# A change to a kernel

A Trainium2 kernel in raw Bass. Each change is traced through the code before it is run; then its result is given, and at the end why.

## The inputs

From the reference program:

~~~python
D_MODEL = 2048
BATCH = 1
SEQ = 256
DEPTH = 1
CHUNK = 64
HG_HEADS = 8
HG_DK = 128
HG_DV = 128
HG_WIDTH = HG_HEADS * HG_DV
AT_HEADS = 16
AT_DH = 64
AT_WIDTH = AT_HEADS * AT_DH
LEFT_CHUNKS = 8
BAND = (LEFT_CHUNKS + 1) * CHUNK
REL_CLIP = 256
N_REL = 2 * REL_CLIP + 1
D_FF = 4 * D_MODEL
N_BRANCH = 2
EPS = 1e-6
D_IN = 4 * HG_WIDTH + 3 * AT_WIDTH + N_BRANCH * D_MODEL
SPLIT_POINTS = (HG_WIDTH, 2 * HG_WIDTH, 3 * HG_WIDTH, 4 * HG_WIDTH,
                4 * HG_WIDTH + AT_WIDTH, 4 * HG_WIDTH + 2 * AT_WIDTH, 4 * HG_WIDTH + 3 * AT_WIDTH)
GRID_W = 64
GM_GROUPS = 8
GM_HEAD = 128
GM_WIDTH = GM_GROUPS * GM_HEAD
CHUNK_2 = 128
NA_HEADS = 16
NA_HEAD_DIM = 64
NA_WIDTH = NA_HEADS * NA_HEAD_DIM
NA_KR = 8
NA_KC = 16
IN_COLS = 2 * GM_WIDTH + 3 * NA_WIDTH + N_BRANCH * D_MODEL
D_FF_2 = 5504
CONV_W = 3
RMS_EPS = 1e-6
LN_EPS = 1e-5
NEG_INF = -1e30
_drawn_inputs = setup_inputs
def setup_inputs(seed=0):
    out = dict(first_inputs(seed))
    for name, value in second_inputs(seed + 1).items():
        if name != "x":
            out[name + "_2"] = value
    return out
def setup_inputs(seed=0):
    import zlib
    import numpy as np
    out = dict(_drawn_inputs(seed))
    spreads = {}
    factors = {'hg_norm_w': 6.794,
     'rel_bias': 5.947,
     'norm_mix_w': 4.459,
     'gm_ln_b_2': 8.0,
     'conv_b_2': 8.0,
     'norm_mlp_w': 8.0}
    for name, (base, spread) in spreads.items():
        noise = np.random.default_rng([zlib.crc32(name.encode()), seed]).standard_normal(out[name].shape)
        drawn = base * np.exp(spread * noise) if base else spread * noise
        out[name] = __import__('jax').numpy.asarray(drawn.astype(out[name].dtype))
    for name, factor in factors.items():
        out[name] = (out[name] * factor).astype(out[name].dtype)
    return out
~~~

## The kernel

This version passes the check below. Parts that the changes do not touch are left out, as marked.

~~~python
from contextlib import ExitStack
import concourse.bass as bass
import numpy as np
from concourse import mybir
F32 = mybir.dt.float32
F32R = mybir.dt.float32r
BF16 = mybir.dt.bfloat16
ALU = mybir.AluOpType
ACT = mybir.ActivationFunctionType
AX_X = mybir.AxisListType.X
ds = bass.ds
P = 128
T = 256
NT = T // P
D = 2048
KD = D // P
# ... lines 17 to 24 left out
MASKED = -3.0e38
RMS_EPS = 1e-6
LN_EPS = 1e-5
NREL_COLS = 384
# ... lines 29 to 34 left out
class Phase:
    def __init__(self, name, before, iters, blocks, tiles, crosses, shapes=None):
# ... lines 37 to 50 left out
    def cross(self, i, c):
        return self.cbase + self.crosses * i + c
# ... lines 53 to 97 left out
    out, before = {}, None
    for name, iters, blocks, tiles, crosses, shapes in plan:
        before = out[name] = Phase(name, before, iters, blocks, tiles, crosses, shapes)
# ... lines 101 to 111 left out
):
    ph = phases()
    last_phase = ph["ffn2last"]
    with ExitStack() as ctx:
# ... lines 116 to 127 left out
        G = sb("G", [P, 2 * KD, T])
# ... lines 129 to 138 left out
        work = sb("work", [P, 9, T + 2])
        cross = sb("cross", [P, 2, T])
        rs = sb("rs", [P, T])
# ... lines 142 to 146 left out
        AT = sb("AT", [P, 3, P])
# ... lines 148 to 152 left out
        bias = sb("bias", [P, 2, NREL_COLS])
# ... lines 154 to 158 left out
        eps_rms, eps_ln, hgw = small[:, 0:1], small[:, 1:2], small[:, 2:3]
        lbc, omlb, fm2 = small[:, 8:16], small[:, 16:24], small[:, 24:40]
        lbt = small[:, 40:64]
        def wk(n):
            return work[:, n, 0:T]
# ... lines 164 to 181 left out
        hi_done, lo_ready, w_used = sem("hi_done"), sem("lo_ready"), sem("w_used")
        acc_free, cross_ready = sem("acc_free"), sem("cross_ready")
# ... lines 184 to 191 left out
        def S(name):
            if name not in names:
                names[name] = sem(name)
            return names[name]
# ... lines 196 to 198 left out
        def _(sp):
# ... lines 200 to 210 left out
            def side(name, i, b):
                if name == "heads1" and b == 6:
                    offset = i * (2 * N_REL) + 1
                    sp.wait_ge(S("scores_read1"), i * 2)
                    sp.dma_start(bias[:, :, :], bass.AP(tensor=rel_bias.tensor, offset=offset,
                                                        ap=[[1, P], [N_REL, 2], [1, NREL_COLS]])).then_inc(S("bias1_in"), 16)
# ... lines 217 to 244 left out
        def _(pe):
# ... lines 246 to 267 left out
            def bank_free(p, i, t):
                pe.wait_ge(acc_free, p.tile(i, t) - 1 + TILE_CREDIT)
            def rms_sum(source=0, dst=psS):
                nc.tensor.matmul(dst[:, 0:T], ones[:, :], sqacc[:, source, :], start=True, stop=True).then_inc(stat_done, 1)
# ... lines 272 to 284 left out
            def transpose_pair(src, wait_name, full_name, read=None):
                def job(i):
                    if read is not None:
                        pe.wait_ge(S(read), i + 1)
                    pe.wait_ge(S(wait_name), i + 1)
                    for a in range(NT):
                        done = nc.tensor.transpose(psT[:, a * P:(a + 1) * P], src[:, a * P:(a + 1) * P], ident[:, :])
                    done.then_inc(S(full_name), 1)
                return job
            def decays(k):
                a, h = divmod(k, 2)
                def job(i):
                    if k == 0:
                        pe.wait_ge(S("lg_lo_ready"), i + 1)
                    else:
                        pe.wait_ge(S("decay_exp"), i * 4 + k)
                    rhs = sums[:, 4 * h + a:4 * h + a + 4, :]
                    nc.tensor.matmul(psE[:, :], lg_hi[:, a, :], rhs, start=True, stop=False)
                    nc.tensor.matmul(psE[:, :], lg_lo[:, a, :], rhs, start=False, stop=True).then_inc(S("decay_full"), 1)
                return job
            def pair_products(k):
                a, h = divmod(k, 2)
                def job(i):
                    pe.wait_ge(S("qE_ready"), i * 4 + k + 1)
                    pe.wait_ge(S("kE_ready"), i * 4 + k + 1)
                    if k:
                        pe.wait_ge(S("psA_read"), i * 4 + k)
                    for l in range(4):
                        if (k, l) in ((0, 0), (3, 3)):
                            lhsT, rhs = wk(1)[:, a * P:(a + 1) * P], wk(2)[:, a * P:(a + 1) * P]
                        else:
                            lhsT, rhs = HS[:, 2, l, :], HS[:, 1, l, :]
                        done = nc.tensor.matmul(psA[:, l * P:(l + 1) * P], lhsT, rhs, start=True, stop=True)
                    done.then_inc(S("pairs_full"), 1)
                return job
            def tile_pairs(i):
                pe.wait_ge(S("psA_read"), i * 4 + 4)
                nc.tensor.matmul(psA[:, 0:P], kTop[:, :], HS[:, 1, 3, :], start=True, stop=True).then_inc(S("top_full"), 1)
            def scan_out(i):
                pe.wait_ge(S("AT_ready"), i + 1)
                pe.wait_ge(S("top_copied"), i + 1)
                pe.wait_ge(S("v_ready"), i + 1)
# ... lines 327 to 329 left out
            def scan_rms(i):
# ... lines 331 to 345 left out
            def prob_transposes(h, x):
                parts = [(0, 0), (0, 1), (1, 1)] if x == 1 else [(0, 0), (0, 1), (1, 0), (1, 1)]
                def job(i):
                    pe.wait_ge(S(f"probs_ready{x}"), i * 2 + 2)
                    pe.wait_ge(S(f"av_ready{x}") if h == 0 else S(f"pT_ready{x}"), i + 1 if h == 0 else i * 2 + 1)
                    for n, (k, q) in enumerate(parts):
                        done = nc.tensor.transpose(psT[:, n * P:(n + 1) * P], probs[:, q, h, k * P:(k + 1) * P], ident[:, :])
                    done.then_inc(S(f"pT_full{x}"), 1)
                return job
            def attend(h, x):
                def job(i):
                    pe.wait_ge(S(f"pT_ready{x}"), i * 2 + h + 1)
                    dst = psS[64 * h:64 * h + 64, :]
                    nc.tensor.matmul(dst[:, 0:T], av_nat[:, 0, 64 * h:64 * h + 64], pT[:, 0:2, :],
                                     start=True, stop=False, skip_group_check=True)
                    if x == 1:
                        done = nc.tensor.matmul(dst[:, P:T], av_nat[:, 1, 64 * h:64 * h + 64], pT[:, 2, :],
                                                start=False, stop=True, skip_group_check=True)
                    else:
                        done = nc.tensor.matmul(dst[:, 0:T], av_nat[:, 1, 64 * h:64 * h + 64], pT[:, 2:4, :],
                                                start=False, stop=True, skip_group_check=True)
# ... lines 367 to 385 stand in the diff
                    pe.wait_ge(sq_added, KD)
# ... lines 387 to 392 left out
            def branches(name):
# ... lines 394 to 396 left out
                for i in range(p.iters):
                    for b in range(p.blocks):
                        pe.wait_ge(acc_free, p.tile(i, b) - 3 + TILE_CREDIT)
                        if b < 2:
                            pe.wait_ge(acc_free, p.tbase - 1 + b + TILE_CREDIT)
# ... lines 402 to 416 left out
            def ffn_bank_free(p, i, t):
                back = 1 if p.name.endswith("first") and t < 4 else 3
                pe.wait_ge(acc_free, p.tile(i, t) - back + TILE_CREDIT)
            def ffn(name, i, X, A, ready, finish=None, operand=None, sums=0):
                p, tile, waited = ph[name], 0, set()
                for b, s in enumerate(FFN[name]):
# ... lines 423 to 433 left out
                    if s.group not in waited:
                        pe.wait_ge(ready, made(name, i, s.group) + nk)
                        waited.add(s.group)
# ... lines 437 to 459 left out
            for t in range(HEADS):
                pe.wait_ge(S("gv_ready"), t + 1)
                done = nc.tensor.matmul(psT[:, 0:T], ones[:, :], G[:, 24 + t, :], start=t == 0, stop=t == HEADS - 1)
# ... lines 463 to 467 left out
            def mix(i):
                pe.wait_ge(S("vn_ready"), i + 1)
                for n in range(NT):
                    done = nc.tensor.matmul(psA[:, n * P:(n + 1) * P], v_nat[:, n, :],
                                            HS[:, 0:2, :, :].rearrange("p a b c -> p (a b c)")[:, ds(i * P, P)],
                                            start=True, stop=True)
                done.then_inc(S("mix_full"), 1)
            after2 = {
# ... lines 476 to 480 left out
                13: [prob_transposes(0, 2)],
                14: [attend(0, 2), prob_transposes(1, 2)],
                15: [attend(1, 2)],
# ... lines 484 to 503 left out
            pe.wait_ge(S("sqf_added"), KD)
# ... lines 505 to 510 stand in the diff
            act.dma_start(cols[:, :], columns).then_inc(v_in, 16)
            act.dma_start(Gf[:, 4736:4736 + 9 * P], range_sums).then_inc(S("sums_in"), 16)
            act.dma_start(ident[:, :], identity).then_inc(c_in, 16)
            act.dma_start(hgw, hg_norm).then_inc(S("hgw_in"), 16)
            act.dma_start(Gf[:, 5888:5888 + 9 * P], pair_masks).then_inc(S("masks_in"), 16)
            act.dma_start(convc[:, :, :].rearrange("p t j -> p (t j)"), conv_columns).then_inc(S("conv_in"), 16)
            def round_block(p, i, b):
# ... lines 518 to 522 left out
                if p.block(i, c) >= RAW + SLOTS:
                    act.wait_ge(w_used, p.block(i, b) + 1)
                act.activation(w_hi[s][:, 0:n], w_raw[s][:, 0:n], ACT.Copy).then_inc(hi_done, 1)
            def copy_cross(p, i, c, b, bank):
                act.wait_ge(w_used, p.block(i, b) + 1)
                act.activation(cross[:, c % 2, :], bank[:, T:2 * T], ACT.Copy).then_inc(cross_ready, 1)
            def rstd(dst, src, width, eps, tmp, done):
                link(act.activation(tmp, src, ACT.Ln, bias=eps, scale=1.0 / width))
                act.activation(dst, tmp, ACT.Exp, scale=-0.5).then_inc(done, 1)
            p = ph["heads1"]
            act.wait_ge(S("eps_set"), 4)
            act.wait_ge(v_in, 16)
            for j in range(KD):
# ... lines 536 to 538 left out
                    act.wait_ge(sq_added, j - 5)
                act.activation(wk(3 + j % 6), hT[:, j, :], ACT.Square).then_inc(sq_ready, 1)
# ... lines 541 to 546 stand in the diff
                act.wait_ge(S("lb_max"), 1)
                act.activation(lbt[:, 0:16], lbt[:, 0:16], ACT.Exp).then_inc(S("lb_exp"), 1)
            def round_sums():
                act.wait_ge(S("sums_in"), 16)
                link(act.activation(sums[:, :, :].rearrange("p a b -> p (a b)"), Gf[:, 4736:4736 + 9 * P], ACT.Copy))
            def round_masks():
                act.wait_ge(S("masks_in"), 16)
                link(act.activation(masks[:, :, :].rearrange("p a b -> p (a b)"), Gf[:, 5888:5888 + 9 * P], ACT.Copy))
            def sigmoid_of(n, wait_name, done_name, i):
                act.wait_ge(S(wait_name), i + 1)
                act.activation(wk(4), wk(n), ACT.Sigmoid).then_inc(S(done_name), 1)
            def softmax_exp(a, nk, x, i):
                act.wait_ge(S(f"max_ready{x}"), i * 2 + a + 1)
                for h in range(2):
                    ins = act.activation(probs[:, a, h, 0:nk], probs[:, a, h, 0:nk], ACT.Exp,
                                         bias=soft[:, 1, a, h:h + 1], accum_out=soft[:, 2, a, h:h + 1])
                    ins.then_inc(S(f"exp_done{x}"), 1)
            def evac_pT(h, x, i):
                n = 3 if x == 1 else 4
                act.wait_ge(S(f"pT_full{x}"), i * 2 + h + 1)
                if h == 1:
                    act.wait_ge(S(f"attended{x}"), i * 2 + 1)
                act.activation(pT[:, 0:n, :], psT[:, 0:n * P], ACT.Copy).then_inc(S(f"pT_ready{x}"), 1)
            def high_of_attention(x, i, X):
                act.wait_ge(S(f"attended{x}"), i * 2 + 2)
                act.activation(X[:, ds(i + HEADS, 1), 0:T], psS[:, 0:T].rearrange("p (a t) -> p a t", a=1),
                               ACT.Copy).then_inc(S(f"ybh_ready{x}"), 1)
            for i in range(p.iters):
                for b in range(p.blocks):
# ... lines 576 to 581 left out
                        first_stat()
                    if i == 0 and b == 5:
# ... lines 584 to 603 stand in the diff
                            act.wait_ge(S("kE_ready"), i * 4 + k)
                        act.activation(HS[:, 0, :, :], psE[:, :], ACT.Exp).then_inc(S("decay_exp"), 1)
# ... lines 606 to 631 stand in the diff
            def free_cross(p, i, t):
# ... lines 633 to 638 stand in the diff
                        round_block(p, i, b)
                        gate = G[:, ds(gate_of(i, b), 1), :]
                        act.activation(gate, gate, ACT.Sigmoid).then_inc(S(f"gates_ready{x}"), 1)
                        free_cross(p, i, b)
                        copy_cross(p, i, b, b, four_banks[b % 4])
                        for j in mixed_before(b, p.blocks):
                            act.wait_ge(S(f"mz_ready{x}"), i * 8 + j + 1)
                            act.activation(X[:, ds(i * 8 + j, 1), 0:T], work[:, 2 * (j % 2):2 * (j % 2) + 1, 0:T], ACT.Copy)\
                               .then_inc(S(f"mh_ready{x}"), 1)
            def operand_tile(n, X, j, wcol, p, i, t):
                act.wait_ge(acc_free, p.tile(i, t) + 1 + TILE_CREDIT)
                act.wait_ge(sq_added, n)
                act.activation(sqb[:, 0:1, :], hT[:, ds(j, 1), :], ACT.Square).then_inc(sq_ready, 1)
                act.activation(X[:, ds(j, 1), 0:T], hT[:, ds(j, 1), :], ACT.Copy, scale=wcol).then_inc(uh_ready, 1)
            def out_projection(name, X, n0, c0):
                p = ph[name]
                for i in range(p.iters):
                    for b in range(p.blocks):
                        round_block(p, i, b)
                        if b % 2:
                            j = i * 8 + b // 2
# ... lines 660 to 665 stand in the diff
                operand_tile(2 * KD + j, XY, j, fm2[:, j:j + 1], p, 0, j)
                if j:
# ... lines 668 to 670 left out
            def ffn1(name, i):
                p, tile, c = ph[name], 0, 0
                for b, s in enumerate(FFN[name]):
                    round_block(p, i, b)
                    if s.kind == "up" and s.half:
# ... lines 676 to 679 left out
                        act.activation(XU[:, ring_half(s.group, s.t), 0:T], wk(1), ACT.Copy).then_inc(S("act1_hi"), 1)
# ... lines 681 to 683 left out
                    tile += s.half if s.kind == "up" else 1
            ffn1("ffn1first", 0)
# ... lines 686 to 691 stand in the diff
            act.activation(rs1[:, :], rs[:, :], ACT.Exp, scale=-0.5).then_inc(S("rs1_ready"), 1)
# ... lines 693 to 698 stand in the diff
                if b % 2:
                    t = b // 2
# ... lines 701 to 706 stand in the diff
            for i in range(p.iters):
                for b in range(p.blocks):
                    round_block(p, i, b)
# ... lines 710 to 718 stand in the diff
                    if b == 6:
                        act.wait_ge(S("ya_z2"), i + 1)
                        act.activation(XU[:, ds(i, 1), 0:T], work[:, 1:2, 0:T], ACT.Copy).then_inc(S("yah_ready2"), 1)
                    if b == 8:
                        act.wait_ge(S("avT_full2"), i + 1)
                        act.activation(av_nat[:, :, :], psT[:, 0:T], ACT.Copy).then_inc(S("av_ready2"), 1)
                    if b == 7:
                        softmax_exp(0, T, 2, i)
                    if b == 9:
                        softmax_exp(1, T, 2, i)
                    if b == 13:
                        evac_pT(0, 2, i)
                    if b == 14:
                        evac_pT(1, 2, i)
                    if b == 15:
# ... lines 734 to 739 stand in the diff
                act.wait_ge(acc_free, p.tile(0, j) + 1 + TILE_CREDIT)
                if j >= 2:
                    act.wait_ge(S("outT_full"), j - 1)
                act.activation(sqb[:, j % 2, :], hT[:, j, :], ACT.Copy,
# ... lines 744 to 747 left out
            def ffn2(name, i):
                p, tile, c = ph[name], 0, 0
                for b, s in enumerate(FFN[name]):
                    round_block(p, i, b)
                    if b and complete(FFN[name][b - 1]):
# ... lines 753 to 756 left out
                        act.activation(wk(2 + u.value), work[:, u.value, 0:T], ACT.Identity, scale=convc[:, 0, ds(ch, 1)],
                                       bias=convc[:, 3, ds(ch, 1)]).then_inc(S("conv_first"), 1)
                        if u.value == 0:
                            act.wait_ge(S("gate_conv"), n + 1)
                            act.activation(wk(4), wk(2), ACT.Silu).then_inc(S("gate_silu"), 1)
                        else:
                            act.wait_ge(S("act2_z"), n + 1)
                            act.activation(XY[:, ring_half(u.group, u.t), 0:T], wk(5), ACT.Copy).then_inc(S("act2_hi"), 1)
                    if complete(s):
                        free_cross(p, i, tile)
                        copy_cross(p, i, c, b, ffn_bank(name, tile))
                        c += 1
# ... lines 769 to 777 stand in the diff
            link(act.activation(small[:, 4:6], psT[:, 0:NT], ACT.Ln, bias=eps_rms, scale=1.0 / D))
            act.activation(small[:, 6:8], small[:, 4:6], ACT.Exp, scale=-0.5).then_inc(S("out_rstd"), 1)
            act.wait_ge(S("out_rstd"), 1)
            act.wait_ge(S("out_copied"), KD)
            for c in range(2):
                part = Gf[:, D + c * D // 2:D + (c + 1) * D // 2]
                act.activation(part, part, ACT.Copy, scale=small[:, 7:8]).then_inc(S("out_scaled1"), 1)
# ... lines 785 to 791 left out
        def _(pool):
            def add_square(n):
                pool.wait_ge(sq_ready, n + 1)
                nc.gpsimd.tensor_tensor(sqacc[:, 0, :], sqacc[:, 0, :], sqb[:, 0, :], ALU.add).then_inc(sq_added, 1)
# ... lines 796 to 803 left out
            for j in range(KD):
                pool.wait_ge(sq_ready, j + 1)
                nc.gpsimd.tensor_tensor(sqacc[:, 0, :], sqacc[:, 0, :], wk(3 + j % 6), ALU.add).then_inc(sq_added, 1)
                pool.wait_ge(sq_added, j + 1)
# ... lines 808 to 815 stand in the diff
                        else:
                            pool.wait_ge(S("pairs_full"), i * 4 + k)
# ... lines 818 to 832 left out
            for b in range(p.blocks):
                add_square(2 * KD + b)
                pool.wait_ge(sq2_ready, b + 1)
                nc.gpsimd.tensor_tensor(sqacc[:, 1, :], sqacc[:, 1, :], sqb[:, 1, :], ALU.add).then_inc(sq2_added, 1)
# ... lines 837 to 843 left out
            for b in range(p.blocks):
                pool.wait_ge(S("sqf_ready"), b + 1)
                nc.gpsimd.tensor_tensor(sqacc[:, 0, :], sqacc[:, 0, :], wk(6 + b % 2), ALU.add).then_inc(S("sqf_added"), 1)
                pool.wait_ge(S("sqf_added"), b + 1)
        @block.vector
        def _(dve):
            link = Link(dve, dve_step)
            V = nc.vector
            def mark(ins, s, value):
                ins.then_inc(s, 1)
                dve.wait_ge(s, value)
            def low_part(p, i, b):
# ... lines 856 to 860 left out
                V.tensor_tensor(w_lo[s][:, 0:n], w_raw[s][:, 0:n], w_hi[s][:, 0:n].bitcast(F32),
                                ALU.subtract).then_inc(lo_ready, 1)
            def tile_sum(p, i, c, b, t, bank, dst):
                dve.wait_ge(cross_ready, p.cross(i, c) + 1 - RAW // 2)
                mark(V.tensor_tensor(dst, bank[:, 0:T], cross[:, c % 2, :], ALU.add), acc_free,
                     p.tile(i, t) + 1 + TILE_CREDIT)
            def scaled_tile(p, i, c, b, t, bank, dst, s, value):
                tile_sum(p, i, c, b, t, bank, dst)
                mark(V.tensor_tensor(dst, dst, rs[:, :], ALU.mult), s, value)
            for n, (dst, value) in enumerate(((eps_rms, RMS_EPS), (eps_ln, LN_EPS), (small[:, 3:4], 0.0), (small[:, 4:5], 0.0))):
                V.memset(dst, value).then_inc(S("eps_set"), 1)
            for n in range(TILE_CREDIT):
                V.memset(small[:, 5 + n:6 + n], 0.0).then_inc(acc_free, 1)
            dve.wait_ge(S("eps_set"), 4)
            dve.wait_ge(acc_free, TILE_CREDIT)
# ... lines 876 to 878 left out
            mark(V.tensor_tensor(lbt[:, 8:16], cols[:, C_LB + 8:C_LB + 16], lbt[:, 16:24], ALU.subtract), S("lb_max"), 1)
# ... lines 880 to 894 left out
            def lower_bounds():
                dve.wait_ge(S("lb_exp"), 1)
                link(V.tensor_tensor(lbt[:, 16:24], lbt[:, 0:8], lbt[:, 8:16], ALU.add))
                link(V.reciprocal(lbt[:, 16:24], lbt[:, 16:24]))
                link(V.tensor_tensor(lbc, lbt[:, 0:8], lbt[:, 16:24], ALU.mult))
                link(V.tensor_tensor(omlb, lbt[:, 8:16], lbt[:, 16:24], ALU.mult))
            def first_tile(t, bank, dst):
                dve.wait_ge(w_used, 2 * t + 2)
                mark(V.tensor_copy(dst, bank[:, 0:T]), acc_free, t + 1 + TILE_CREDIT)
            def gate_query(i):
                dve.wait_ge(S("hq_sig"), i + 1)
                mark(V.scalar_tensor_tensor(wk(2), wk(2), HG_SCALE, wk(4), ALU.mult, ALU.mult), S("q_ready"), i + 1)
            def forget_gate(i):
                dve.wait_ge(S("hf_sig"), i + 1)
                link(V.tensor_scalar(wk(0), wk(4), omlb[:, ds(i, 1)], lbc[:, ds(i, 1)], ALU.mult, ALU.add))
                mark(V.tensor_scalar(wk(1), wk(0), -1.0, 1.0, ALU.mult, ALU.add), S("g_ready"), i + 1)
            def softmax_front(a, nk, x, i):
                dve.wait_ge(S(f"scores_full{x}"), i * 2 + a + 1)
                for h, bank in enumerate((psS, psX)):
                    c1 = P * a + T - 1
                    rel = bias[:, h, c1:(c1 - nk if c1 >= nk else None):-1]
                    link(V.scalar_tensor_tensor(probs[:, a, h, 0:nk], bank[:, 0:nk], AT_SCALE, rel, ALU.mult, ALU.add))
                mark(V.reduce_max(soft[:, 0, a, :], probs[:, a, :, 0:nk], AX_X), S(f"scores_read{x}"), i * 2 + a + 1)
                mark(V.tensor_scalar(soft[:, 1, a, :], soft[:, 0, a, :], -1.0, None, ALU.mult), S(f"max_ready{x}"), i * 2 + a + 1)
            def softmax_back(a, nk, x, i):
                dve.wait_ge(S(f"exp_done{x}"), i * 4 + 2 * a + 2)
                link(V.reciprocal(soft[:, 3, a, :], soft[:, 2, a, :]))
                link(V.tensor_scalar(probs[:, a, 0, 0:nk], probs[:, a, 0, 0:nk], soft[:, 3, a, 0:1], None, ALU.mult))
                mark(V.tensor_scalar(probs[:, a, 1, 0:nk], probs[:, a, 1, 0:nk], soft[:, 3, a, 1:2], None, ALU.mult),
                     S(f"probs_ready{x}"), i * 2 + a + 1)
            def low_of_attention(x, i, X):
                dve.wait_ge(S(f"ybh_ready{x}"), i + 1)
                mark(V.tensor_tensor(X[:, ds(i + HEADS, 1), T:2 * T], psS[:, 0:T].rearrange("p (a t) -> p a t", a=1),
                                     X[:, ds(i + HEADS, 1), 0:T].bitcast(F32), ALU.subtract), S(f"yb_ready{x}"), i + 1)
            p = ph["heads1"]
            for i in range(p.iters):
                for b in range(p.blocks):
                    if p.block(i, b):
                        low_part(p, i, b)
                    t = b // 2
# ... lines 935 to 976 stand in the diff
                        q = wk(2)[:, (k // 2) * P:(k // 2 + 1) * P].rearrange("p (a t) -> p a t", a=1)
                        if k == 0:
# ... lines 979 to 988 stand in the diff
                        mark(V.tensor_tensor(HS[:, 3, :, :], psA[:, :].rearrange("p (l t) -> p l t", l=4),
                                             masks[:, m0:m0 + 4, :], ALU.mult), S("psA_read"), i * 4 + k + 1)
                        dst = AT[:, 2 * a, :] if h == 0 else wk(8)[:, 0:P]
                        link(V.tensor_reduce(dst, HS[:, 3, :, :].rearrange("p l t -> p t l"), AX_X, ALU.add))
                        if h:
                            ins = V.tensor_tensor(AT[:, 2 * a, :], AT[:, 2 * a, :], wk(8)[:, 0:P], ALU.add)
                            if a:
# ... lines 996 to 1001 stand in the diff
                        scaled_tile(p, i, 6, b, 6, bank, wk(5), S("avz_ready"), i + 1)
# ... lines 1003 to 1015 stand in the diff
                                              rs[:, :].rearrange("p (a t) -> p a t", a=1), ALU.mult)
                        if n == 3:
# ... lines 1018 to 1030 stand in the diff
                        low_of_attention(1, i, XY)
            def branches(name, X):
                p, x = ph[name], name[-1]
                for i in range(p.iters):
                    for b in range(p.blocks):
# ... lines 1036 to 1038 left out
                        z = work[:, at + half:at + half + 1, 0:T]
                        tile_sum(p, i, b, b, b, four_banks[b % 4], wk(at + half))
                        gate = G[:, ds(gate_of(i, b), 1), :]
                        dve.wait_ge(S(f"gates_ready{x}"), i * 16 + b + 1)
                        link(V.tensor_tensor(z, z, gate, ALU.mult))
                        if half:
                            mark(V.tensor_tensor(wk(at), wk(at), wk(at + 1), ALU.add), S(f"mz_ready{x}"), i * 8 + j + 1)
                        for j in mixed_before(b, p.blocks):
                            dve.wait_ge(S(f"mh_ready{x}"), i * 8 + j + 1)
                            mark(V.tensor_tensor(X[:, ds(i * 8 + j, 1), T:2 * T], work[:, 2 * (j % 2):2 * (j % 2) + 1, 0:T],
                                                 X[:, ds(i * 8 + j, 1), 0:T].bitcast(F32), ALU.subtract),
                                 S(f"m_ready{x}"), i * 8 + j + 1)
            def add_to_residual(p, i, b, t, bank, j):
                dve.wait_ge(w_used, p.block(i, b) + 1)
                h = hT[:, ds(j, 1), :]
                link(V.tensor_tensor(h, bank[:, 0:T].rearrange("p (a t) -> p a t", a=1), h, ALU.add))
                mark(V.tensor_tensor(h, bank[:, T:2 * T].rearrange("p (a t) -> p a t", a=1), h, ALU.add), acc_free,
                     p.tile(i, t) + 1 + TILE_CREDIT)
            def low_operand(n, X, j, wcol):
                dve.wait_ge(uh_ready, n + 1)
                mark(V.scalar_tensor_tensor(X[:, ds(j, 1), T:2 * T], hT[:, ds(j, 1), :], wcol,
                                            X[:, ds(j, 1), 0:T].bitcast(F32), ALU.mult, ALU.subtract), x_ready, n + 1)
            def out_projection(name, X, n0, c0):
                p = ph[name]
                for i in range(p.iters):
                    for b in range(p.blocks):
                        low_part(p, i, b)
                        if b % 2:
                            j = i * 8 + b // 2
                            add_to_residual(p, i, b, b // 2, acc[b // 2 % 2], j)
                            low_operand(n0 * KD + j, X, j, cols[:, ds(j + c0, 1)])
# ... lines 1070 to 1072 left out
            def ffn1(name, i):
                p, tile, c = ph[name], 0, 0
                for b, s in enumerate(FFN[name]):
                    low_part(p, i, b)
                    bank = ffn_bank(name, tile)
                    if s.kind == "up" and s.half:
                        tile_sum(p, i, c, b, tile, bank, wk(0))
                        link(V.tensor_tensor(wk(0), wk(0), rs[:, :], ALU.mult))
                        n, at = made(name, i, s.group) + s.t, ring_half(s.group, s.t)
                        mark(V.scalar_tensor_tensor(wk(1), wk(0), 0.0, wk(0), ALU.max, ALU.mult), S("act1_z"), n + 1)
                        dve.wait_ge(S("act1_hi"), n + 1)
                        mark(V.tensor_tensor(XU[:, at, T:2 * T], wk(1), XU[:, at, 0:T].bitcast(F32), ALU.subtract),
# ... lines 1085 to 1099 left out
            mark(V.tensor_tensor(wk(8), wk(8), rs1[:, :], ALU.mult), S("ms2_ready"), 1)
            dve.wait_ge(rs_ready, 3)
            link(V.tensor_tensor(rs[:, :], rs[:, :], rs1[:, :], ALU.mult))
# ... lines 1103 to 1119 left out
            for i in range(p.iters):
                for b in range(p.blocks):
# ... lines 1122 to 1153 left out
                    if b == 9:
                        tile_sum(p, i, 4, b, 4, bank, wk(8))
                        link(V.tensor_tensor(G[:, ds(i * 4, 1), :], work[:, 8:9, 0:T], rs[:, :].rearrange("p (a t) -> p a t", a=1), ALU.mult))
                        softmax_front(1, T, 2, i)
                    if b == 10:
                        softmax_back(1, T, 2, i)
                    if b in (11, 13, 15):
                        n = (b - 9) // 2
                        tile_sum(p, i, 4 + n, b, 4 + n, bank, wk(8))
                        ins = V.tensor_tensor(G[:, ds(i * 4 + n, 1), :], work[:, 8:9, 0:T],
                                              rs[:, :].rearrange("p (a t) -> p a t", a=1), ALU.mult)
                        if n == 3:
                            mark(ins, S("gates_z2"), i + 1)
# ... lines 1167 to 1173 left out
            for val in range(2):
                for edge in (0, T + 1):
                    link(V.memset(work[:, val, edge:edge + 1], 0.0))
            dve.wait_ge(rs_ready, 4)
            def ffn2(name, i):
                p, tile, c = ph[name], 0, 0
                for b, s in enumerate(FFN[name]):
                    low_part(p, i, b)
                    if b and complete(FFN[name][b - 1]):
                        u = FFN[name][b - 1]
                        z, y = work[:, u.value, 1:T + 1], wk(2 + u.value)
# ... lines 1185 to 1187 left out
                        link(V.scalar_tensor_tensor(y, z, convc[:, 1, ds(ch, 1)], y, ALU.mult, ALU.add))
                        ins = V.scalar_tensor_tensor(y, work[:, u.value, 2:T + 2], convc[:, 2, ds(ch, 1)], y, ALU.mult, ALU.add)
                        if u.value == 0:
                            mark(ins, S("gate_conv"), n + 1)
                        else:
                            link(ins)
                            dve.wait_ge(S("gate_silu"), n + 1)
                            mark(V.tensor_tensor(wk(5), wk(4), y, ALU.mult), S("act2_z"), n + 1)
                            dve.wait_ge(S("act2_hi"), n + 1)
                            mark(V.tensor_tensor(XY[:, at, T:2 * T], wk(5), XY[:, at, 0:T].bitcast(F32), ALU.subtract),
                                 S("act2_ready"), n + 1)
                    if complete(s):
                        z = work[:, s.value, 1:T + 1]
                        tile_sum(p, i, c, b, tile, ffn_bank(name, tile), z)
                        mark(V.tensor_tensor(z, z, rs[:, :], ALU.mult), S("conv_z"),
# ... lines 1203 to 1210 left out
            def copy_out(j):
                dve.wait_ge(S("outT_full"), j + 1)
                o = Gf[:, 0:NT * D].rearrange("p (a n) -> p a n", a=NT)[:, :, j * P:(j + 1) * P]
                mark(V.tensor_copy(o, (psE, psA)[j % 2][:, 0:T].rearrange("p (a n) -> p a n", a=NT)), S("out_copied"), j + 1)
# ... lines 1215 to 1225 left out
def weight_block(a, name, i, b):
    def part(w, row, ntiles, col, ncols=P):
        return w[row:row + ntiles * P, col:col + ncols].reshape(ntiles, P, ncols).transpose(1, 0, 2)
# ... lines 1229 to 1235 stand in the diff
        t = b // 2
        starts = [0, 3, 2, 4]
# ... lines 1238 to 1262 left out
def shape_constants():
# ... lines 1264 to 1279 left out
    window = np.where(inside, 0.0, MASKED).astype(np.float32)[:, ::-1]
# ... lines 1281 to 1307 left out
~~~

## The check

Each version is built for the chip and then run in the instruction-level simulator with its race detector on. The run must end, and the outputs must be finite and agree with the reference within bounds. A version can fail by a data race, a semaphore race, a deadlock, NaN or inf, wrong values, a read of memory that it has not written, or a refusal by the build. The simulator fills memory that was never written with NaN and refuses most reads of bytes that still belong to an earlier tile.

## Change 1, to the kernel above

~~~diff
--- before.py
+++ after.py
@@ -367,19 +367,20 @@
                     done.then_inc(S(f"attended{x}"), 1)
                 return job
             after1 = {
-                7: [transpose_pair(wk(0), "lg_ready", "lgT_full")],
-                8: [decays(0)],
+                5: [transpose_pair(wk(0), "lg_ready", "lgT_full")],
+                6: [decays(0)],
+                8: [pair_products(0), decays(1)],
                 9: [transpose_pair(wk(5), "vi_ready", "vT_full")],
-                10: [pair_products(0), decays(1)],
-                12: [pair_products(1), decays(2)],
+                10: [pair_products(1), decays(2)],
+                12: [pair_products(2), decays(3)],
                 13: [scores(0, P, 1)],
-                14: [pair_products(2), decays(3), transpose_pair(wk(5), "avz_ready", "avT_full", "v_ready")],
+                14: [pair_products(3), transpose_pair(wk(5), "avz_ready", "avT_full", "v_ready")],
                 15: [scores(1, T, 1)],
-                16: [pair_products(3)],
-                18: [tile_pairs],
-                19: [scan_out, prob_transposes(0, 1)],
-                20: [attend(0, 1), prob_transposes(1, 1)],
-                21: [scan_rms, attend(1, 1)],
+                17: [tile_pairs],
+                18: [scan_out],
+                19: [prob_transposes(0, 1)],
+                20: [scan_rms, attend(0, 1), prob_transposes(1, 1)],
+                21: [attend(1, 1)],
             }
             def first_sum(i):
                 if i == 0:
@@ -505,6 +506,7 @@
             for a in range(NT):
                 done = nc.tensor.matmul(psT[:, a:a + 1], sqacc[:, 0, a * P:(a + 1) * P], ones[:, 0:1], start=True, stop=True)
             done.then_inc(S("out_sum"), 1)
+        LOG_EXP = "natural_log_exp_and_others"
         @block.scalar
         def _(act):
             link = Link(act, act_step)
@@ -541,6 +543,7 @@
                 act.activation(XU[:, j, 0:T], hT[:, j, :], ACT.Copy, scale=cols[:, C_MIX1 + j:C_MIX1 + j + 1]).then_inc(uh_ready, 1)
                 if j == KD - 3:
                     round_block(p, 0, 0)
+            act.preload_act_table_set(LOG_EXP)
             def first_stat():
                 act.wait_ge(stat_done, 1)
                 rstd(rs[:, :], psS[:, 0:T], D, eps_rms, rs1[:, :], rs_ready)
@@ -584,20 +587,24 @@
                         round_sums()
                     if i == 0 and b == 6:
                         round_masks()
+                    if i and b == 0:
+                        act.preload_act_table(ACT.Sigmoid)
                     if b == (1 if i else 4):
+                        sigmoid_of(0, "hf_z", "hf_sig", i)
+                    if b == (3 if i else 4):
+                        act.wait_ge(S("g_ready"), i + 1)
                         sigmoid_of(2, "hq_z", "hq_sig", i)
-                    if b == (3 if i else 4):
-                        act.wait_ge(S("q_ready"), i + 1)
-                        sigmoid_of(0, "hf_z", "hf_sig", i)
+                        act.preload_act_table(ACT.Ln)
+                        act.activation(wk(0), wk(0), ACT.Ln).then_inc(S("lg_ready"), 1)
+                        act.preload_act_table(ACT.Sigmoid)
                     if b == 5:
-                        act.wait_ge(S("g_ready"), i + 1)
-                        sigmoid_of(3, "hg_z", "hg_sig", i)
-                        act.activation(wk(0), wk(0), ACT.Ln).then_inc(S("lg_ready"), 1)
-                    if b == 7:
                         act.wait_ge(S("lgT_full"), i + 1)
                         act.activation(lg_hi[:, :, :], psT[:, 0:T], ACT.Copy).then_inc(S("lg_hi_ready"), 1)
-                    if b in (8, 10, 12, 14):
-                        k = (b - 8) // 2
+                        act.wait_ge(S("q_ready"), i + 1)
+                        sigmoid_of(3, "hg_z", "hg_sig", i)
+                        act.preload_act_table_set(LOG_EXP)
+                    if b in (6, 8, 10, 12):
+                        k = (b - 6) // 2
                         act.wait_ge(S("decay_full"), i * 4 + k + 1)
                         if k:
                             act.wait_ge(S("qE_ready"), i * 4 + k)
@@ -606,26 +613,27 @@
                     if b == 9:
                         act.wait_ge(S("vT_full"), i + 1)
                         act.activation(v_nat[:, :, :], psT[:, 0:T], ACT.Copy).then_inc(S("v_ready"), 1)
+                    if b == 13:
+                        softmax_exp(0, P, 1, i)
                     if b == 14:
                         act.wait_ge(S("avT_full"), i + 1)
                         act.activation(av_nat[:, :, :], psT[:, 0:T], ACT.Copy).then_inc(S("av_ready1"), 1)
-                    if b == 13:
-                        softmax_exp(0, P, 1, i)
                     if b == 15:
                         softmax_exp(1, T, 1, i)
-                    if b == 18:
+                    if b == 17:
                         act.wait_ge(S("top_full"), i + 1)
                         act.activation(AT[:, 1, :], psA[:, 0:P], ACT.Copy).then_inc(S("top_copied"), 1)
-                    if b == 19:
+                    if b == 18:
                         act.wait_ge(S("o_full"), i + 1)
                         act.activation(wk(0), psE[:, 0:T], ACT.Copy).then_inc(S("o_copied"), 1)
+                    if b == 19:
                         evac_pT(0, 1, i)
                     if b == 20:
-                        evac_pT(1, 1, i)
-                    if b == 21:
                         act.wait_ge(S("o_sum"), i + 1)
                         link(act.activation(wk(5), psE[:, 0:T], ACT.Ln, bias=eps_rms, scale=1.0 / P))
                         act.activation(wk(5), wk(5), ACT.Exp, scale=-0.5).then_inc(S("o_rstd"), 1)
+                        evac_pT(1, 1, i)
+                    if b == 21:
                         act.wait_ge(S("ya_z1"), i + 1)
                         act.activation(XY[:, ds(i, 1), 0:T], work[:, 0:1, 0:T], ACT.Copy).then_inc(S("yah_ready1"), 1)
                         high_of_attention(1, i, XY)
@@ -633,6 +641,7 @@
                 act.wait_ge(acc_free, p.tile(i, t) - 1 + TILE_CREDIT)
             def branches(name, X):
                 p, x = ph[name], name[-1]
+                act.preload_act_table(ACT.Sigmoid)
                 act.wait_ge(S(f"gates_z{x}"), HEADS)
                 for i in range(p.iters):
                     for b in range(p.blocks):
@@ -660,6 +669,7 @@
                             operand_tile(n0 * KD + j, X, j, cols[:, ds(j + c0, 1)], p, i, b // 2)
             branches("branch1", XU)
             out_projection("out1", XY, 1, C_MLP1)
+            act.preload_act_table_set(LOG_EXP)
             act.wait_ge(stat_done, 2)
             rstd(rs[:, :], psS[:, 0:T], D, eps_rms, rs1[:, :], rs_ready)
             def next_operand(p, j):
@@ -686,6 +696,7 @@
             for i in range(ph["ffn1"].iters):
                 ffn1("ffn1", i)
             ffn1("ffn1last", 0)
+            act.preload_act_table_set(LOG_EXP)
             next_operand(ph["ffn1last"], KD - 1)
             act.wait_ge(stat_done, 3)
             link(act.activation(rs[:, :], psS[:, 0:T], ACT.Ln, bias=eps_rms, scale=1.0 / D))
@@ -693,6 +704,7 @@
             act.wait_ge(S("ms2_ready"), 1)
             link(act.activation(rs[:, :], wk(8), ACT.Ln, bias=eps_rms, scale=1.0 / D))
             act.activation(rs[:, :], rs[:, :], ACT.Exp, scale=-0.5).then_inc(rs_ready, 1)
+            act.preload_act_table(ACT.Gelu_apprx_tanh)
             p = ph["gmv"]
             for b in range(p.blocks):
                 round_block(p, 0, b)
@@ -701,6 +713,7 @@
                     copy_cross(p, 0, t, b, acc[t % 2])
                     act.wait_ge(S("gv_z"), t + 1)
                     act.activation(G[:, 24 + t, :], G[:, 24 + t, :], ACT.Gelu_apprx_tanh).then_inc(S("gv_ready"), 1)
+            act.preload_act_table_set(LOG_EXP)
             act.wait_ge(S("gv_sq_used"), HEADS)
             rstd(rs1[:, :], psE[:, 0:T], WIDTH, eps_ln, wk(4), S("gv_rstd"))
             p = ph["heads2"]
@@ -710,9 +723,12 @@
                     t = b // 2
                     if b % 2:
                         copy_cross(p, i, t, b, acc[t % 2])
+                    if b == 0:
+                        act.preload_act_table(ACT.Gelu_apprx_tanh)
                     if b == 1:
                         act.wait_ge(S("u_z"), i + 1)
                         act.activation(wk(0), wk(0), ACT.Gelu_apprx_tanh).then_inc(S("u_ready"), 1)
+                        act.preload_act_table_set(LOG_EXP)
                     if b == 4:
                         act.wait_ge(S("vh_full"), i + 1)
                         act.activation(v_nat[:, :, :], psT[:, 0:T], ACT.Copy).then_inc(S("vn_ready"), 1)
@@ -734,6 +750,7 @@
                         high_of_attention(2, i, XU)
             branches("branch2", XY)
             out_projection("out2", XU, 3, C_FFN2)
+            act.preload_act_table_set(LOG_EXP)
             act.wait_ge(stat_done, 5)
             rstd(rs[:, :], psS[:, 0:T], D, eps_rms, rs1[:, :], rs_ready)
             def final_tile(p, j):
@@ -769,9 +786,11 @@
                     if name == "ffn2last" and b:
                         final_tile(p, b - 1)
                     tile += s.half if s.kind == "up" else (2 if s.group < 0 else 1)
+            act.preload_act_table(ACT.Silu)
             ffn2("ffn2first", 0)
             for i in range(ph["ffn2"].iters):
                 ffn2("ffn2", i)
+            act.preload_act_table_set(LOG_EXP)
             ffn2("ffn2last", 0)
             final_tile(ph["ffn2last"], KD - 1)
             act.wait_ge(S("out_sum"), 1)
@@ -808,8 +827,8 @@
             p = ph["heads1"]
             for i in range(p.iters):
                 for b in range(p.blocks):
-                    if b in (8, 10, 12, 14):
-                        k = (b - 8) // 2
+                    if b in (6, 8, 10, 12):
+                        k = (b - 6) // 2
                         pool.wait_ge(S("decay_exp"), i * 4 + k + 1)
                         if k == 0:
                             pool.wait_ge(S("g_ready"), i + 1)
@@ -935,42 +954,32 @@
                     bank = acc_first if t == 0 else acc[(t - 1) % 2]
                     if i == 0:
                         if b == 1:
-                            first_tile(0, bank, wk(2))
+                            first_tile(0, bank, wk(0))
                         if b == 3:
-                            first_tile(1, bank, wk(0))
+                            first_tile(1, bank, wk(2))
                         if b == 4:
                             dve.wait_ge(rs_ready, 1)
+                            mark(V.tensor_tensor(wk(0), wk(0), rs[:, :], ALU.mult), S("hf_z"), 1)
+                            lower_bounds()
+                            forget_gate(i)
                             mark(V.tensor_tensor(wk(2), wk(2), rs[:, :], ALU.mult), S("hq_z"), 1)
-                            lower_bounds()
                             gate_query(i)
-                            mark(V.tensor_tensor(wk(0), wk(0), rs[:, :], ALU.mult), S("hf_z"), 1)
-                            forget_gate(i)
                     else:
                         if b == 1:
-                            scaled_tile(p, i, 0, b, 0, bank, wk(2), S("hq_z"), i + 1)
+                            scaled_tile(p, i, 0, b, 0, bank, wk(0), S("hf_z"), i + 1)
                         if b == 2:
+                            forget_gate(i)
+                        if b == 3:
+                            scaled_tile(p, i, 1, b, 1, bank, wk(2), S("hq_z"), i + 1)
+                        if b == 4:
                             gate_query(i)
-                        if b == 3:
-                            scaled_tile(p, i, 1, b, 1, bank, wk(0), S("hf_z"), i + 1)
-                        if b == 4:
-                            forget_gate(i)
                     if b == 5:
                         scaled_tile(p, i, 2, b, 2, bank, wk(3), S("hg_z"), i + 1)
-                    if b == 6:
-                        dve.wait_ge(S("hg_sig"), i + 1)
-                        if i == 0:
-                            dve.wait_ge(S("hgw_in"), 16)
-                        link(V.scalar_tensor_tensor(wk(3), wk(3), hgw, wk(4), ALU.mult, ALU.mult))
-                    if b == 7:
                         dve.wait_ge(S("lg_hi_ready"), i + 1)
                         mark(V.tensor_tensor(lg_lo[:, :, :], psT[:, 0:T].rearrange("p (a k) -> p a k", a=NT),
                                              lg_hi[:, :, :].bitcast(F32), ALU.subtract), S("lg_lo_ready"), i + 1)
-                        scaled_tile(p, i, 3, b, 3, bank, wk(5), S("vi_ready"), i + 1)
-                    if b == 8:
-                        dve.wait_ge(S("bias1_in"), 16 * i + 16)
-                        link(V.memset(bias[0:64, :, P:P + 64], MASKED))
-                    if b in (8, 10, 12, 14):
-                        k = (b - 8) // 2
+                    if b in (6, 8, 10, 12):
+                        k = (b - 6) // 2
                         dve.wait_ge(S("decay_exp"), i * 4 + k + 1)
                         if k:
                             dve.wait_ge(S("pairs_full"), i * 4 + k)
@@ -979,10 +988,15 @@
                             link(V.tensor_tensor(kTop[:, :], HS[:, 0, 0, :], wk(1)[:, 0:P], ALU.mult))
                         mark(V.tensor_tensor(HS[:, 1, :, :], HS[:, 0, :, :], q.to_broadcast([P, 4, P]), ALU.mult),
                              S("qE_ready"), i * 4 + k + 1)
-                    if b == 9:
-                        scaled_tile(p, i, 4, b, 4, bank, wk(7), S("k_z"), i + 1)
-                    if b in (10, 12, 14, 16):
-                        k = (b - 10) // 2
+                    if b == 6:
+                        dve.wait_ge(S("hg_sig"), i + 1)
+                        if i == 0:
+                            dve.wait_ge(S("hgw_in"), 16)
+                        link(V.scalar_tensor_tensor(wk(3), wk(3), hgw, wk(4), ALU.mult, ALU.mult))
+                    if b == 7:
+                        scaled_tile(p, i, 3, b, 3, bank, wk(5), S("vi_ready"), i + 1)
+                    if b in (8, 10, 12, 14):
+                        k = (b - 8) // 2
                         a, h = divmod(k, 2)
                         dve.wait_ge(S("pairs_full"), i * 4 + k + 1)
                         m0 = 4 * h + a
@@ -996,6 +1010,10 @@
                                 mark(ins, S("AT_ready"), i + 1)
                             else:
                                 link(ins)
+                    if b == 9:
+                        scaled_tile(p, i, 4, b, 4, bank, wk(7), S("k_z"), i + 1)
+                        dve.wait_ge(S("bias1_in"), 16 * i + 16)
+                        link(V.memset(bias[0:64, :, P:P + 64], MASKED))
                     if b == 11:
                         scaled_tile(p, i, 5, b, 5, bank, wk(6), S("qk_ready1"), i + 1)
                     if b == 13:
@@ -1003,13 +1021,7 @@
                         softmax_front(0, P, 1, i)
                     if b == 14:
                         softmax_back(0, P, 1, i)
-                    if b == 15:
-                        tile_sum(p, i, 7, b, 7, bank, wk(8))
-                        link(V.tensor_tensor(G[:, ds(i * 4, 1), :], work[:, 8:9, 0:T], rs[:, :].rearrange("p (a t) -> p a t", a=1), ALU.mult))
-                        softmax_front(1, T, 1, i)
-                    if b == 16:
-                        softmax_back(1, T, 1, i)
-                    if b in (17, 19, 21):
+                    if b in (15, 17, 19, 21):
                         n = (b - 15) // 2
                         tile_sum(p, i, 7 + n, b, 7 + n, bank, wk(8))
                         ins = V.tensor_tensor(G[:, ds(i * 4 + n, 1), :], work[:, 8:9, 0:T],
@@ -1018,13 +1030,18 @@
                             mark(ins, S("gates_z1"), i + 1)
                         else:
                             link(ins)
-                    if b == 19:
+                    if b == 15:
+                        softmax_front(1, T, 1, i)
+                    if b == 16:
+                        softmax_back(1, T, 1, i)
+                    if b == 18:
                         dve.wait_ge(S("o_copied"), i + 1)
                         mark(V.tensor_tensor(wk(4), wk(0), wk(0), ALU.mult), S("o_sq"), i + 1)
-                    if b == 21:
+                    if b == 20:
                         dve.wait_ge(S("o_rstd"), i + 1)
                         link(V.tensor_tensor(wk(0), wk(0), wk(5), ALU.mult))
                         mark(V.tensor_tensor(wk(0), wk(0), wk(3), ALU.mult), S("ya_z1"), i + 1)
+                    if b == 21:
                         dve.wait_ge(S("yah_ready1"), i + 1)
                         mark(V.tensor_tensor(XY[:, ds(i, 1), T:2 * T], work[:, 0:1, 0:T],
                                              XY[:, ds(i, 1), 0:T].bitcast(F32), ALU.subtract), S("ya_ready1"), i + 1)
@@ -1229,7 +1246,7 @@
     half = b % 2
     if name == "heads1":
         t = b // 2
-        starts = [0, 1, 3, 2, 5, 4, 6]
+        starts = [1, 0, 3, 2, 5, 4, 6]
         col = starts[t] * WIDTH + i * P if t < 7 else (7 * WIDTH + (t - 7) // 2 * D + (t - 7) % 2 * P + i * (2 * P))
         return part(a["w_in"][0], half * BLOCK, KB, col)
     if name == "heads2":
~~~

### Trace

1. Hunks in order.
 - PE `after1`: log-gate transpose moves 7→5, `decays(0)` 8→6, pair products to 8/10/12/14, `tile_pairs` 17, `scan_out` 18, `prob_transposes(0, 1)` 19, `scan_rms` 20. Banks psT, psE, psA, psS.
 - ACT: table preloads. In heads1 `hf` goes before `hq`, `Ln` before the `hg` sigmoid, `lg_hi` copy at 5, decay exps at 6/8/10/12, top copy 17, o copy 18, norm 20.
 - Further preloads stand around the branches, norms, Gelu and Silu.
 - Pool: kE slots at 6/8/10/12.
 - DVE: tile 0 goes to wk(0), tile 1 to wk(2); `lg_lo` at 5, qE at 6/8/10/12, psA reads at 8/10/12/14, bias memset at 9, gate tiles merged, o square 18, `ya_z1` 20.
 - Host: `starts = [1, 0, 3, 2, 5, 4, 6]`.

2. Do the weights match the destinations? Old: start 0 (q) to wk(2), start 1 (f) to wk(0). New tile 0 has start 1 and goes to wk(0) as `hf_z`; tile 1 has start 0 and goes to wk(2) as `hq_z`. The other five starts are unchanged. The swap is consistent for i = 0 (`first_tile`) and i > 0 (`scaled_tile`).

3. Gates, i = 0, b = 4. DVE: `hf_z`=1, `lower_bounds()` (waits `lb_exp`), then `forget_gate` waits `hf_sig`=1. ACT waits `hf_z` 1, writes wk(4), increments `hf_sig`. DVE reads wk(4), writes wk(0) and wk(1), `g_ready`=1. ACT waits `g_ready` 1 before overwriting wk(4) with the q sigmoid, and needs `hq_z`, which DVE gives before waiting on `hq_sig`. `lb_exp` is issued in `first_stat`, whose call stands before the sigmoids. `omlb` and `lbc` are both formed before `forget_gate`. No cycle.

4. Is `Ln` on wk(0) safe in place? It follows `act.wait_ge(S("g_ready"), i + 1)`, and `g_ready` is marked on the instruction that reads wk(0) to form wk(1). The third sigmoid, into wk(4), waits `q_ready`, the mark of the q multiply that reads wk(4). Both dependencies are waited for.

5. Gates, i = 1. DVE b1 writes wk(0), `hf_z`=2; ACT b1 `hf_sig`=2; DVE b2 `g_ready`=2; DVE b3 `hq_z`=2; ACT b3 `hq_sig`=2, `lg_ready`=2; DVE b4 `q_ready`=2. Does DVE's b1 write meet an old reader of wk(0)? At i = 0 ACT copied it into XY and incremented `yah_ready1`, which DVE waited for at b21; DVE's own read there is marked. wk(1) at b2: its PE readers ended with `pairs_full` 4, waited at b14. wk(4): PE's `scan_rms` read is covered by ACT's `o_sum` wait at b20. Clear for the middle and last trips too.

6. Block 5. PE waits `lg_ready`, transposes into psT, `lgT_full`. ACT copies to `lg_hi`, `lg_hi_ready`. DVE first makes `hg_z`, then waits `lg_hi_ready`, subtracts from psT and marks `lg_lo_ready`. ACT then waits `q_ready` (DVE b4) and `hg_z` (given before the `lg_hi` wait). Could DVE starve PE? PE block 5 lies before this job, and DVE's wait needs nothing from block 6. The two psT reads are serialised, so no bank meets two engines. Old psT use: `evac_pT(1, 1, i-1)` was waited for by PE in `attend(1, 1)`.

7. Are `sums` and `masks` rounded early enough? `round_sums()` runs at i = 0, b = 5 ahead of the `lg_hi` copy in ACT code, with a link; PE's `decays(0)` waits `lg_lo_ready`, behind that copy. `round_masks()` at b = 6 stands ahead of the first decay Exp; DVE's first mask read at b8 follows its `decay_exp` wait. The body of `Link` is left out; its role as same-engine completion wait is the passing kernel's.

8. Decay chain, i = 0. b6: `decay_full` 1, `decay_exp` 1, `qE_ready` 1, `kE_ready` 1. b8: PE `pairs_full` 1, then `decays(1)` waits `decay_exp` 1, `decay_full` 2. ACT k=1 waits qE and kE 1 before overwriting HS[:, 0]. DVE b8 waits `decay_exp` 2 and `pairs_full` 1, writes HS[:, 1], then reads psA, `psA_read` 1. b10: PE waits `psA_read` 1. b12: `psA_read` 2. b14: `pair_products(3)` waits qE 4 (DVE b12) and `psA_read` 3 (DVE b12); DVE b14 waits `pairs_full` 4. Pool's k = (b - 6)//2 gives the same 0..3. Last i = 7: values 28 to 32, same differences.

9. First k of the next i: ACT overwrites HS[:, 0] without a qE wait. The old `qE_ready` and `kE_ready` reach ACT through PE's `pair_products(3)`, in-order `top_full`, and `o_full`. DVE's kTop write at b6 waits `decay_exp`, behind PE's `tile_pairs` and `scan_out`, so kTop and HS[:, 1, 3] are no longer read. PE rewrites psA at b8 after `scan_out` waited `top_copied`.

10. DVE's new b8 order puts qE(1) ahead of the psA read (0). Does qE(1) need psA_read? `decays(1)` does not wait for it; it uses psE. No cycle. `wk(8)` scratch for k = 1, 3 at b10 and b14 is DVE's alone at that time; gate tiles use it from b15 on the same engine, behind links.

11. Bias. SP side loads at b6 after `scores_read1` ≥ 2i. DVE waits `bias1_in` 16i + 16 at b9 and sets the mask; first use is `softmax_front` at b13.

12. Tail. b17: `tile_pairs` waits `psA_read` 4 (b14); ACT top copy. b18: `scan_out` waits `AT_ready` (b14), `top_copied`, `v_ready`; ACT copies psE to wk(0), whose transpose finished at b5; DVE squares into wk(4). b19: `prob_transposes(0, 1)` needs `probs_ready1` 2 (b16) and `av_ready1` (b14); ACT evacuates. b20: PE `scan_rms`, then `attend(0, 1)` on `pT_ready1` 1, then transposes. ACT waits `o_sum` before `evac_pT(1)`, matching PE's order. DVE b20 waits `o_rstd`. b21: ACT waits `ya_z1` (DVE b20), `attend(1, 1)` waits `pT_ready1` 2. No wait points forward. wk(5): avz was transposed at b14 before ACT writes it at b20.

13. Merged gate tiles: for b = 15, n = 0, tile 7, G[4i], as before; link instead of mark since n ≠ 3. `gates_z1` still increments once per i.

14. Can hidden entries collide? Lines 387 to 392 attach `first_sum` somewhere in PE; its result must exist for `rs_ready` 1, used at b4, so key 5 or later is implausible, but it is not visible.

15. Preloads. The Trainium skill (ScalarE: Activation LUTs) says the named set holds both exp and ln, that copy-like functions sit in every set, and that a load is put before any activation needing one. Would a Silu use in "ffn2last" under LOG_EXP be wrong? If it occurs, that placement covers it. Sigmoid at i = 0, b4 has no preload and relies on the same. Whether `preload_act_table_set` takes this string is not shown.

16. Forecast: the version should pass. The riskiest new access is the wk(4) rewrite by the q sigmoid, closed by `act.wait_ge(S("g_ready"), i + 1)`; next is DVE's wk(0) write at b1, closed by the `yah_ready1` wait. The residual risk lies in the unseen lines and the preload calls.

Verdict before the run: it passes the check (chance of passing: 87 in 100).

### Result

The version failed with a data race.

~~~text
RaceCondition: Single-core race (core 0)
WRITE(cross) without proper synchronization with prior op READ(cross) which is DVE instruction #127, but this WRITE is only synchronized with DVE instructions through #125.
Prior Instruction I-26414 : DVE TensorTensor wait:S[cross_ready]>=9 out=[dt.float32@work_set+2064:[[2322, 128], [1, 256]]] in=[dt.float32@acc1_set:[[512, 128], [1, 256]], dt.float32@cross_set:[[512, 128], [1, 256]]] op=AluOpType.add  update:S[acc_free]++1
Current Instruction I-20454 : ACT Activation wait:S[w_used]>=24 out=[dt.float32@cross_set:[[512, 128], [1, 256]]] in=[dt.float32@acc_first_set+256:[[512, 128], [1, 256]], 0, 1, 0] func=ActivationFunctionType.Copy  update:S[cross_ready]++1
~~~

## Trying a fix

`cross_ready>=9` with destination `wk(8)` and bank acc1 is DVE's `tile_sum` of tile 10, i = 0, b = 21 (`RAW // 2` likely 2). The ACT write waiting `w_used>=24` is `copy_cross` for i = 1, b = 1. With 11 tiles per trip, tiles 10 and 0 both take `cross[:, 0, :]`, although they are adjacent. PE's `bank_free` only proves the tile two back consumed, so `w_used` does not cover this read. Formerly ACT's `ya_z1` wait did, because DVE marked it at b = 21 after that sum; the new `if b == 20:` marks it before. ACT needs proof of tile 10's sum before the next trip. An `acc_free` wait in ACT's b = 21 branch supplies it and keeps the earlier norm. Branches are already covered by `gates_z1`.

~~~diff
--- before.py
+++ after.py
@@ -638,4 +638,5 @@
                         act.activation(XY[:, ds(i, 1), 0:T], work[:, 0:1, 0:T], ACT.Copy).then_inc(S("yah_ready1"), 1)
                         high_of_attention(1, i, XY)
+                        act.wait_ge(acc_free, p.tile(i, 10) + 1 + TILE_CREDIT)
             def free_cross(p, i, t):
                 act.wait_ge(acc_free, p.tile(i, t) - 1 + TILE_CREDIT)
~~~

The count is exactly the one `tile_sum` marks for tile 10, so the slot's last read precedes the next trip's copy. DVE reaches that mark before its `yah_ready1` and `ybh_ready1` waits, and ACT has likely issued block 21's copy already, so no cycle should form. Later `acc_free` increments follow on DVE in order. Within a trip, same-slot tiles are two apart and covered by `bank_free`. A second race among the moved jobs could still have been hidden. Chance of passing: 87 in 100.

The patched version passed the check.

The run confirms that the `acc_free` wait closes the reported race and that no second fault shows; the patched version was not run on a chip. It cures the fault. It orders a little more than the race needs: ACT waits for tile 10's sum before any block of the next trip, and the last trip's wait doubles `gates_z1`. A wait in `copy_cross` before the activation would come later. `RAW // 2` as 2 and block 21's copy order were guesses at left-out lines.

## Why change 1 failed

The rule, from the overview page of the Trainium skill, is that engines run independently and that unordered access to the same memory is a hazard. Before the change, ACT's `act.wait_ge(S("ya_z1"), i + 1)` protected the reused slot of `cross` without naming it. On a chip ACT could overwrite values that DVE still has to read, giving wrong sums.

The trace in hindsight. No step visited `cross`. Step 5 traced the i = 1 entry for wk(0), wk(1) and wk(4), and left out another write that ACT makes there to a reused buffer: `copy_cross` into `cross[:, c % 2, :]`. Step 12 recorded "ACT waits `ya_z1` (DVE b20)" only as a check against deadlock. It did not ask which DVE work the old mark at b = 21 had also covered. Step 13 is true of the b = 15 tile and of `gates_z1`, but it did not compare the sum of tile 10 with `ya_z1`, which that sum now follows.

Writing out the slots over the end of a trip shows the repeat, and `act.wait_ge(w_used, p.block(i, b) + 1)` names no DVE read. Step 16 therefore ranked the wrong accesses as riskiest.

To carry over. When a mark moves earlier on its engine, list every access that used to precede it and now follows it, and check whether another engine's wait on it was protecting a reused buffer. For a two-slot buffer indexed by a counter local to the trip, compare the last slots of one trip with the first of the next; when the count is odd, the last and the first are the same slot.
